# A change to a kernel

A Trainium2 kernel in raw Bass. Each change is traced through the code before it is run; then its result is given, and at the end why.

## The inputs

From the reference program:

~~~python
D_MODEL = 1024
BATCH = 1
SEQ = 256
DEPTH = 2
D_CONV = D_MODEL
CONV_GROUPS = 8
SHORT_CONV_K = 3
D_RNN = D_MODEL
RNN_HEADS = 4
RNN_HEAD_DIM = D_RNN // RNN_HEADS
RNN_CONV_K = 4
LRU_C = 8.0
N_BRANCH = 2
D_FF = 2816
D_IN = 3 * D_CONV + 2 * D_RNN + N_BRANCH * D_MODEL
SPLITS = (D_CONV, 2 * D_CONV, 3 * D_CONV, 3 * D_CONV + D_RNN, 3 * D_CONV + 2 * D_RNN)
ALPHA = (2.0 * DEPTH) ** 0.25
BETA = (8.0 * DEPTH) ** -0.25
LN_EPS = 1e-5
DEPTH_2 = 1
CHUNK = 64
QBLK = 128
EPS = 1e-6
REC_HEADS = 4
REC_DK = 128
REC_DV = 128
REC_W = REC_HEADS * REC_DV
ATT_HEADS = 8
ATT_DH = 64
ATT_W = ATT_HEADS * ATT_DH
IDX_HEADS = 8
IDX_DIM = 64
TOPK_MAX = 256
NUM_BUCKETS = 32
MAX_DISTANCE = 128
N_GROUPS = 4
EXPERTS_PER_GROUP = 4
N_EXPERTS = N_GROUPS * EXPERTS_PER_GROUP
TOP_K_EXPERTS = 2
D_EXPERT = 512
MIX_W = REC_W + ATT_W
D_IN_2 = int(sum(IN_SIZES))
IN_OFFSETS = tuple(int(o) for o in np.cumsum(IN_SIZES)[:-1])
_drawn_inputs = setup_inputs
def setup_inputs(seed=0):
    out = dict(first_inputs(seed))
    for name, value in second_inputs(seed + 1).items():
        if name != "x":
            out[name + "_2"] = value
    return out
def setup_inputs(seed=0):
    import zlib
    import numpy as np
    out = dict(_drawn_inputs(seed))
    spreads = {}
    factors = {'b_merge': 2.964,
     'rg_b': 6.037,
     'norm1_g_2': 3.137,
     'norm2_g_2': 8.0,
     'lb_logits_2': 8.0,
     'rec_out_g_2': 8.0,
     'q_norm_g_2': 8.0,
     'k_norm_g_2': 8.0,
     'idx_k_norm_g_2': 3.952,
     'idx_k_norm_b_2': 4.735,
     'attn_out_g_2': 8.0,
     'b_rg_2': 8.0,
     'b_re_2': 42.444}
    for name, (base, spread) in spreads.items():
        noise = np.random.default_rng([zlib.crc32(name.encode()), seed]).standard_normal(out[name].shape)
        drawn = base * np.exp(spread * noise) if base else spread * noise
        out[name] = __import__('jax').numpy.asarray(drawn.astype(out[name].dtype))
    for name, factor in factors.items():
        out[name] = (out[name] * factor).astype(out[name].dtype)
    return out
~~~

## The kernel

This version passes the check below. Parts that the changes do not touch are left out, as marked.

~~~python
from contextlib import ExitStack
import numpy as np
import concourse.bass as bass
from concourse import mybir
F32 = mybir.dt.float32
F32R = mybir.dt.float32r
U8 = mybir.dt.uint8
U32 = mybir.dt.uint32
I32 = mybir.dt.int32
ALU = mybir.AluOpType
ACT = mybir.ActivationFunctionType
AX_X = mybir.AxisListType.X
AX_XY = mybir.AxisListType.XY
P = 128
T = 256
TT = T // P
D = 1024
KD = D // P
DEPTH = 2
D_FF = 2816
FFN_STEPS = D_FF // 256
HEADS = 4
# ... lines 23 to 25 left out
RING = 3
UNIT = 2048
# ... lines 28 to 33 left out
UNITS_LAYER = OFF_FFN2 + UNITS_FFN
# ... lines 35 to 38 left out
OFF_WOUT2 = 16
UNITS_2 = 20
UNITS = DEPTH * UNITS_LAYER + UNITS_2
# ... lines 42 to 79 left out
GATHER_BANKS = [(5, 6, 7), (2, 3, 4)]
# ... lines 81 to 83 left out
V_SC, V_RC, V_RCB, V_BM, V_RGB, V_A, NVEC = 0, 3, 7, 8, 10, 12, 13
# ... lines 85 to 87 left out
PROJ_UNITS = [u for u in HALF if u[0] != "gates"]
BANK_USES = [len(PROJ_UNITS[b::4]) for b in range(4)]
MERGE = [(kind, q) for kind in ("conv", "rnn", "wo") for q in range(4)]
ADA_PIECES = 12
# ... lines 92 to 98 stand in the diff
TAKEN = 3.3e38
A_HEADS = 8
A_DH = 64
LEVELS = 8
# ... lines 103 to 126 left out
    for before, (g, u, _) in zip(steps, steps[1:]):
# ... lines 128 to 158 left out
def at(base_round, offset):
    return base_round + offset // RING, offset % RING
def build(nc, t, out):
    ctx = ExitStack()
    with ctx:
        def sb(name, shape, dt=F32, scope=ctx):
            return scope.enter_context(nc.sbuf_tensor(name, shape, dt))
        def sem(name):
            return ctx.enter_context(nc.semaphore(name))
        raw = sb("raw", [P, RING, UNIT])
        whi = sb("whi", [P, RING, UNIT], F32R)
        wlo = sb("wlo", [P, RING, UNIT], F32R)
        x = sb("x_sb", [P, TT, D])
        xT = sb("xT", [P, KD, 2, T], F32R)
        xThi, xTlo = (xT[:, :, part, :] for part in range(2))
# ... lines 174 to 176 left out
        zero_w = sb("zero_w", [P, P], F32R)
# ... lines 178 to 188 left out
        eps = sb("eps", [P, 2])
# ... lines 190 to 197 left out
        def bank(b, a=0, e=512):
            return ps[:, b * 512 + a:b * 512 + e]
        def banks(b, n):
            return ps[:, b * 512:(b + n) * 512]
        def halves(b, n=1):
            return banks(b, n).rearrange("p (c t) -> p c t", t=T)
# ... lines 204 to 242 left out
        gate = sb("gate", [P, TT, 512], F32, b2)
        qk = sb("qk", [P, TT, 1024], F32, b2)
        av = sb("av", [P, TT, 512], F32, b2)
        iqT = sb("iqT", [P, 4, T], F32, b2)
        ikT = sb("ikT", [P, T], F32, b2)
        ikd = sb("ikd", [P, TT, P], F32, b2)
        cat = sb("cat", [P, TT, D], F32, b2)
        outg = sb("outg", [P, 1024], F32, b2)
        qkg = sb("qkg", [P, 4, A_DH], F32, b2)
        small = sb("small", [P, KD, 72], F32, b2)
        iw = sb("iw", [P, TT, 8], F32, b2)
        nrm = sb("nrm", [P, 4, 32], F32, b2)
# ... lines 255 to 257 left out
        xsq = nrm[:, 0, 0:4].rearrange("p (i h) -> p i h", i=TT)
        spares = nrm[:, 0, 4:7]
        rec_scope = ExitStack()
        levels = sb("levels", [P, LEVELS, P], U8, rec_scope)
        qT = sb("qT", [P, HEADS, T], F32, rec_scope)
        fT = sb("fT", [P, HEADS, T], F32, rec_scope)
        kT = sb("kT", [P, HEADS, T], F32, rec_scope)
# ... lines 265 to 270 stand in the diff
        att_scope = ExitStack()
        score = sb("score", [P, 2, T], F32, att_scope)
        hank = sb("hank", [P, A_HEADS, T], F32, att_scope)
        qkT = sb("qkT", [P, 8, T], F32, att_scope)
        lg = sb("lg", [P, A_HEADS, T], F32, att_scope)
        araw = qkT[:, 0:2, :].rearrange("p m t -> p (m t)")
        asum = lg[:, 0:4, :].rearrange("p h t -> p (h t)")
        asq = qkT[:, 2:6, :].rearrange("p (i m) t -> p i (m t)", i=TT)
        pT = qk[:, :, :].rearrange("p k (h t) -> p k h t", h=A_HEADS)
# ... lines 280 to 293 left out
        before = sort2[:, 0:8, :].rearrange("p a b -> p (a b)")
# ... lines 295 to 302 left out
        slot = sb("slot", [P, TT, 2], F32, route)
# ... lines 304 to 354 left out
        hi_done = sem("hi_done")
        lo_done = sem("lo_done")
        used = sem("used")
# ... lines 358 to 378 left out
        x_done = sem("x_done")
# ... lines 380 to 405 left out
        ev = {name: sem(name) for name in (
            "mod_ps mod "
            "gain1_in block2_in gain2_in table_in hank_in router_in rel_out "
            "ss1 std1 x2 ss2 std2 half2 h1_free "
            "evac lvl_ready lvl_ps rec_in recv_ps rec_sq rec_ss rec_std "
            "ik_ps ik_mv ik_std ik_norm ikT_ps ikT qk_ss qk_std qk_norm qkT_ps qkT "
# ... lines 412 to 420 left out
        BASE = ROUND_2
        N_H1, N_CAT, N_H2 = 3 * DEPTH, 3 * DEPTH + 1, 3 * DEPTH + 2
# ... lines 423 to 425 left out
        SPAN = [P, T]
# ... lines 427 to 442 left out
        def unit_split(eng, p):
            eng.wait_ge(lo_done, RING + UNITS + p + 1)
# ... lines 445 to 451 left out
        def pos(h):
            return h % 2 * 4 + h // 2
        def spans(i):
            return banks(4 - 4 * i, 2 + 2 * i).rearrange("p (h s) -> p h s", s=SPAN[i])
        def prob_banks(i):
            return banks(4 - 4 * i, 2 + 2 * i)
# ... lines 458 to 462 left out
        def sp_block2(sp):
            for p in range(6 * EXPERTS):
                q, j = UNIT_OF[p]
                if p < RING:
                    sp.wait_ge(lo_done, UNITS - (UNITS - 1 - p) % RING + RING)
# ... lines 468 to 471 left out
                elif p == 5:
                    sp.wait_ge(x_done, 4 * N_H2 + 4)
# ... lines 474 to 482 left out
                src = t["experts"][bass.ds(e * 6 + j, 1), :, :]
                sp.dma_start(raws[p % RAWS], src.rearrange("o p n -> p (o n)")).then_inc(expert_loaded(p)[0], 16)
# ... lines 485 to 490 left out
        def pool_block2(pool):
# ... lines 492 to 497 left out
            loads += [(qkg[:, n, :], t[name].partition_broadcast(P)) for n, name in
                      enumerate(("q_norm_g_2", "k_norm_g_2", "idx_k_norm_g_2", "idx_k_norm_b_2"))]
            assert len(loads) == BLOCK2_LOADS
            for dst, src in loads:
                pool.dma_start(dst, src).then_inc(ev["block2_in"], 16)
            pool.wait_ge(ev["h1_free"], 1)
            pool.dma_start(lnrow[:, 0, :], t["norm2_g_2"].partition_broadcast(P)).then_inc(ev["gain2_in"], 16)
# ... lines 505 to 516 stand in the diff
            pool.dma_start(rbias[:, 0:4], t["b_rg_2"].partition_broadcast(P)).then_inc(ev["router_in"], 16)
            pool.dma_start(rbias[:, 4:20], t["b_re_2"].partition_broadcast(P)).then_inc(ev["router_in"], 16)
            pool.dma_start(before[:, :], t["c_before"]).then_inc(ev["tables_in"], 16)
            pool.dma_start(iota[:, :], t["c_iota"].partition_broadcast(P)).then_inc(ev["tables_in"], 16)
# ... lines 521 to 527 left out
            pool.dma_start(t["yd"][FAR_SLOT:FAR_SLOT + 1, :].rearrange("o (p c) -> (o p) c", c=P),
                           zero_w[0:KD, :].bitcast(F32)).then_inc(ev["zero_row"], 16)
# ... lines 530 to 540 left out
        def pe_block2(pe, cols_unit, tokens_unit, rows_unit, high_products, low_products, keep_busy, weights_ready):
            mm = nc.tensor.matmul
# ... lines 543 to 559 left out
            for i in range(TT):
                for b in range(2):
                    pe.wait_ge(x_done, N_H1 * 4 + (2 * i + b + 1))
# ... lines 563 to 567 left out
            def first_in_unit():
# ... lines 569 to 578 left out
                last.then_inc(used, 1)
            def level(n):
                pe.wait_ge(ev["lvl_ready"], n + 1)
# ... lines 582 to 587 left out
                for head in range(HEADS):
                    if n == LEVELS:
                        last = mm(bank(b, head * P, (head + 1) * P), k[:, head, 0:P], q[:, head, P:T], start=True, stop=True)
                        continue
                    for i in range(TT):
                        c = (head * 2 + i) * P
# ... lines 594 to 606 stand in the diff
                if u == 3:
                    pe.wait_ge(ev["table_in"], 32)
                    mm(ps[0:A_HEADS, 5 * 512:5 * 512 + HANK], table[:, HANK:], table[:, 0:HANK], start=True,
                       stop=True).then_inc(ev["rel_ps"], 1)
                    pe.wait_ge(ev["block2_in"], 16 * BLOCK2_LOADS)
                    for i in range(TT):
                        for k in range(KD):
                            for part in range(2):
                                last = mm(bank(6 + i, 0, 72), hilo[part][:, k, i * P:(i + 1) * P], small[:, k, :],
                                          start=k == 0 and part == 0, stop=k == KD - 1 and part == 1)
                    last.then_inc(ev["ik_ps"], 1)
                if 5 <= u < 5 + LEVELS + 1:
                    level(u - 5)
                if u == 5 + LEVELS:
# ... lines 621 to 659 stand in the diff
                    c = (4 * half + k) * P
                    last = nc.tensor.transpose(turned(b)[:, k, :], cat[:, i, c:c + P], eye[:, :])
                last.then_inc(xT_ps, 1)
            def wout(q):
                rows_unit(*at(BASE, OFF_WOUT2 + q), xThi[:, 2 * q:2 * q + 2], xTlo[:, 2 * q:2 * q + 2], q == 0, False)
# ... lines 665 to 675 left out
            def turn_probs(i, heads):
                for h in heads:
                    if i == 1:
                        pe.wait_ge(ev["exp1"], h + 1)
                    for kb in range(i + 1):
                        c = (kb * A_HEADS + h) * P
                        last = nc.tensor.transpose(prob_banks(i)[:, c:c + P], logits(i)[:, h, kb * P:(kb + 1) * P], eye[:, :])
                last.then_inc(ev[f"lg_ps{i}"], 1)
            def weigh(i, heads):
                for h in heads:
                    for kb in range(i + 1):
                        head = h % 4 * 2 + h // 4
# ... lines 688 to 705 stand in the diff
            pe.wait_ge(ev["att_sq"], 1)
            wout(0)
            wout_part(1, 0, 0)
            wout_part(1, 0, 1)
# ... lines 710 to 713 left out
            ins.then_inc(used, 1)
            pe.wait_ge(ev["pT1"], 1)
            weigh(1, range(0, 4))
            pe.wait_ge(x_done, 4 * N_CAT + 3)
# ... lines 718 to 721 left out
            pe.wait_ge(xTlo_done, 4 * N_CAT + 3)
# ... lines 723 to 725 left out
            pe.wait_ge(x_done, 4 * N_CAT + 4)
            turn_cat(3)
            wout_part(3, 0, 1).then_inc(y0_done, 1)
            pe.wait_ge(xTlo_done, 4 * N_CAT + 4)
            wout_part(2, 1, 0)
            wout_part(2, 1, 1).then_inc(used, 1)
            wout_part(3, 1, 0).then_inc(y0_done, 1)
            wout_part(3, 1, 1).then_inc(used, 1)
            keep_busy(H2_FILL)
            for i in range(TT):
                for b in range(2):
                    pe.wait_ge(x_done, N_H2 * 4 + (2 * i + b + 1))
# ... lines 738 to 760 left out
            mm(bank(6, 32, 48), ones[:, :], both[:, 1, :], start=False, stop=True).then_inc(ev["rank_ps"], 1)
            idle(PLACE_FILL)
            def gather(c, group):
                q, pair, part = 8 * c + group, group // 2, group % 2
# ... lines 765 to 776 left out
            def product(q, j):
# ... lines 778 to 794 left out
                last.then_inc(used, 1)
            def first_product():
# ... lines 797 to 808 left out
                last.then_inc(used, 1)
# ... lines 810 to 827 left out
            def outputs(q, j):
# ... lines 829 to 849 left out
                last.then_inc(used, 1)
# ... lines 851 to 902 left out
        def act_block2(act, turn, split_xT, silu, hid_hi):
            act_fn = nc.scalar.activation
            def rms_root(name):
                act.wait_ge(ev[f"ss{name}"], 1)
                act_fn(std[:, :, 0], var[:, :, 0], ACT.Sqrt).then_inc(ev[f"std{name}"], 1)
            def modulation(r, b):
                act.wait_ge(ev["mod_ps"], r + 1)
                act_fn(mod[:, 2048 * r:2048 * r + 2048], banks(b, 4), ACT.Copy).then_inc(ev["mod"], 1)
            modulation(0, 0)
            turn(FFN_LAST, UNITS_FFN - 1)
            modulation(1, 4)
            rms_root("1")
            modulation(2, 0)
            split_xT(N_H1)
# ... lines 917 to 924 stand in the diff
                if u < 2:
                    ins = act_fn(qT[:, 2 * c:2 * c + 2, :], src, ACT.Silu)
                elif u < 4:
                    ins = act_fn(fT[:, 2 * c:2 * c + 2, :], src, ACT.Tanh, scale=0.5)
                elif u < 6:
                    ins = act_fn(gate[:, :, cs], src, ACT.Silu)
                elif u < 8:
                    ins = act_fn(vtok[:, :, cs], src, ACT.Copy)
                elif u < 12:
                    o = (u - 8) * T
                    act_fn(qk[:, :, o:o + T], src, ACT.Copy)
                    if u == 8:
                        act.wait_ge(ev["rel_out"], 16)
# ... lines 938 to 945 stand in the diff
                if u == 3:
                    act.wait_ge(ev["rel_ps"], 1)
                    act_fn(relv, ps[0:A_HEADS, 5 * 512:5 * 512 + HANK], ACT.Copy).then_inc(ev["rel"], 1)
                    act.wait_ge(ev["rel"], 1)
                    act.dma_start(t["scratch"], relv).then_inc(ev["rel_out"], 16)
                elif u == 4:
                    act.wait_ge(ev["ik_mv"], 1)
                    act_fn(std[:, :, 0], mv[:, :, 1], ACT.Sqrt, bias=eps[:, 1:2]).then_inc(ev["ik_std"], 1)
# ... lines 954 to 981 stand in the diff
                act_fn(xThi[:, 4 * half:4 * half + 4, i * P:(i + 1) * P], turned(b), ACT.Copy).then_inc(xThi_done, 1)
            def exps(i):
                act.wait_ge(ev[f"lg{i}"], 1)
                for h in range(A_HEADS):
                    c = A_HEADS * i + h
                    if (i, h) == (1, A_HEADS // 2):
                        act.wait_ge(ev["lg1"], 2)
                    ins = act_fn(logits(i)[:, h, :], logits(i)[:, h, :], ACT.Exp, bias=soft[:, 0, c:c + 1],
                                 accum_out=soft[:, 1, c:c + 1])
                    if i == 1:
                        ins.then_inc(ev["exp1"], 1)
# ... lines 993 to 1015 stand in the diff
            act.wait_ge(ev["att_ss"], 2)
            act_fn(nrm[:, 1, 24:32], nrm[:, 0, 24:32], ACT.Sqrt, bias=eps[:, 1:2]).then_inc(ev["att_std"], 1)
            cat_hi(3)
            def stream_squares(i, a, b):
                act_fn(asum[:, a:b], x[:, i, a:b], ACT.Square, accum_out=xsq[:, i, a // 512:a // 512 + 1]).then_inc(ev["ss2"], 1)
# ... lines 1021 to 1023 left out
            act_fn(std[:, 0, :], xsq[:, 0, 0:1], ACT.Sqrt, bias=eps[:, 1:2], scale=1.0 / D).then_inc(ev["std2"], 1)
            def expert_hi(p):
                if p < RING:
                    act.wait_ge(used, UNITS - (UNITS - 1 - p) % RING)
# ... lines 1028 to 1030 left out
                act_fn(splits[p % SPLITS][0], raws[p % RAWS], ACT.Copy).then_inc(hi_done, 1)
# ... lines 1032 to 1036 left out
            act_fn(std[:, 1, :], xsq[:, 1, 1:2], ACT.Sqrt, bias=mv[:, 1, 0:1], scale=1.0 / D).then_inc(ev["std2"], 1)
            act.wait_ge(ev["router_in"], 64)
            act_fn(rwhi[:, :, :], rw[:, :, :], ACT.Copy).then_inc(ev["rw_hi"], 1)
            split_xT(N_H2)
            act.wait_ge(ev["routeT_ps"], 1)
            act_fn(rlogT[:, :], ps[0:20, 4 * 512:4 * 512 + T], ACT.Copy).then_inc(ev["routeT"], 1)
            act_fn(h2split[0], cat[:, :, :], ACT.Copy).then_inc(ev["h2_hi"], 1)
# ... lines 1044 to 1046 left out
            act_fn(rt[:, :, 32:33], rt[:, :, 32:33], ACT.Exp).then_inc(ev["rexp2"], 1)
# ... lines 1048 to 1052 left out
            def select(c, pair):
                q = 8 * c + 2 * pair
                act.wait_ge(xT_ps, XT_DONE + q + 1)
                src = bank(GATHER_BANKS[c][q % 8 % 3]).rearrange("p (k t) -> p k t", k=2)
                act_fn(xsel[:, 0, 2 * pair:2 * pair + 2, c * BATCH:(c + 1) * BATCH], src, ACT.Copy).then_inc(xThi_done, 1)
            def columns(q):
# ... lines 1059 to 1062 left out
                for n, m, width in BLOCKS_OF[q]:
# ... lines 1064 to 1068 left out
                    act_fn(xcur(n), xsel[:, :, :, bass.ds(offset, width)], ACT.Copy).then_inc(ev["xcur"], 1)
            def gate_rows(n):
# ... lines 1071 to 1076 left out
                act_fn(rows_of[m][0], bank(G_BANK[m]), ACT.Silu if width == SLOTS else ACT.Copy).then_inc(silu_done, 1)
            def up_rows(n):
# ... lines 1079 to 1084 left out
                act_fn(rows_of[m][1], bank(U_BANK[m]), ACT.Copy).then_inc(ev["ucopy"], 1)
            def turned_hidden(n):
# ... lines 1087 to 1094 left out
                act_fn(hT_of[m][0].rearrange("p f s -> p (f s)"), bank(T_BANK[m]), ACT.Copy).then_inc(hhi_done, 1)
            def rows_out(n):
# ... lines 1097 to 1100 left out
                if width == SLOTS:
                    act_fn(ybuf[:, n % 2, 0:512], bank(Y_BANK[m]), ACT.Copy).then_inc(ev["y_left"], 1)
                else:
                    act_fn(ybuf[0:LIGHT, n % 2, :], banks(Y_BANK[m], 2)[LIGHT:, :], ACT.Copy).then_inc(ev["y_left"], 1)
# ... lines 1105 to 1112 left out
            for q in range(EXPERTS + 1):
# ... lines 1114 to 1131 left out
                else:
                    act.wait_ge(ev["shareT_ps"], 1)
                    act_fn(share[:, :, :, :].rearrange("p n i s -> p (n i s)"), bank(5), ACT.Copy).then_inc(ev["shareT"], 1)
                if q == EXPERTS:
                    act.wait_ge(ev["weighed"], 1)
                    unit_split(act, expert_unit(EXPERTS - 2, 4))
                    for i in range(TT):
                        act.wait_ge(back[i], 32)
                        act_fn(raw[:, 2, i * D:(i + 1) * D], raw[:, i, 0:D], ACT.Identity,
                               scale=rt[:, i, 33:34]).then_inc(ev["first_w"], 1)
# ... lines 1142 to 1146 left out
        def dve_block2(dve, pieces, turn, split_xT, hid_lo, refine):
# ... lines 1148 to 1150 left out
            def head_norms(count, n):
                v.tensor_scalar(nrm[:, 3, 0:count], nrm[:, 0, 0:count], 1.0 / n, RMS_EPS, ALU.mult, ALU.add)
                dve.drain()
                refine(nrm[:, 2, 0:count], nrm[:, 1, 0:count], nrm[:, 3, 0:count], newt[:, 0:count])
            def modulate(shift):
                refine(rstd[:, :, 0], std[:, :, 0], var[:, :, 0], newt[:, 0:TT])
                for i in range(TT):
# ... lines 1158 to 1161 left out
                    for cs in pieces(i):
                        v.tensor_tensor(cat[:, i, cs], cat[:, i, cs], row(mod, shift)[:, cs],
                                        ALU.add).then_inc(x_done, 2 - i)
# ... lines 1165 to 1199 left out
            def decays(n):
# ... lines 1201 to 1205 left out
                if n == LEVELS:
                    v.memset(tick[:, :], 0.0).then_inc(ev["lvl_ready"], 1)
                    return
                shape = [P, f.shape[1], h]
                v.tensor_tensor(s[:, :, 0, :], s[:, :, 0, :], f[:, :, 1, h - 1:h].to_broadcast(shape),
                                ALU.mult).then_inc(ev["lvl_ready"], 1)
# ... lines 1212 to 1218 stand in the diff
                    dve.wait_ge(ev["ik_ps"], 1)
                    for i in range(TT):
                        v.bn_stats(stats[:, i, 0, :], bank(6 + i, 0, A_DH))
                        v.tensor_scalar(iw[:, i, :], bank(6 + i, A_DH, 72), float(np.float32(A_HEADS ** -0.5)),
                                        A_DH ** -0.5, ALU.mult, ALU.mult)
# ... lines 1224 to 1227 left out
                if n == 0:
                    dve.wait_ge(ev["evac"], 4)
# ... lines 1230 to 1236 left out
                    ins.then_inc(ev["lvl_ready"], 1)
# ... lines 1238 to 1252 left out
                    v.tensor_copy(ikd[:, :, A_DH:], ikd[:, :, 0:A_DH]).then_inc(ev["ik_norm"], 1)
                elif 0 < n <= LEVELS:
                    dve.wait_ge(ev["lvl_ps"], n)
                    select(n - 1)
                    decays(n)
                if 8 <= u < 12:
                    dve.wait_ge(ev["evac"], u + 1)
# ... lines 1260 to 1286 stand in the diff
                v.tensor_scalar(sc, rl[:, 0, :], iw[:, i, 0:1], None, ALU.mult)
                dve.drain()
# ... lines 1289 to 1301 stand in the diff
                    v.match_replace(out=sc, in_to_replace=top8[:, :], in_values=sc, imm_value=-TAKEN)
                    dve.drain()
                v.tensor_scalar(sc, sc, -(BIG + TAKEN) / 2, -1.0e30, ALU.is_gt, ALU.mult)
                dve.drain()
            def mask(i):
                dve.wait_ge(ev[f"lg{i}_ps"], 1)
                n = SPAN[i]
                step = A_HEADS // (i + 1)
                for h in range(0, A_HEADS, step):
                    hs, cs = slice(h, h + step), slice(A_HEADS * i + h, A_HEADS * i + h + step)
                    v.tensor_tensor(logits(i)[:, hs, :], spans(i)[:, hs, :],
                                    score[:, i:i + 1, 0:n].to_broadcast([P, step, n]), ALU.add)
                    dve.drain()
                    v.tensor_reduce(soft[:, 2, cs], logits(i)[:, hs, :], AX_X, ALU.max)
                    dve.drain()
                    v.tensor_scalar(soft[:, 0, cs], soft[:, 2, cs], -1.0, None, ALU.mult).then_inc(ev[f"lg{i}"], 1)
            def cat_lo(j):
                half, i, b = CAT_TURNS[j]
                dve.wait_ge(xThi_done, 4 * N_CAT + j + 1)
                ks, sl = slice(4 * half, 4 * half + 4), slice(i * P, (i + 1) * P)
                v.tensor_tensor(xTlo[:, ks, sl], turned(b), xThi[:, ks, sl].bitcast(F32), ALU.subtract).then_inc(xTlo_done, 1)
            def shares(i):
# ... lines 1324 to 1326 left out
                else:
                    dve.wait_ge(ev["exp1"], A_HEADS)
# ... lines 1329 to 1334 left out
            def mean_square(i):
                ns, cs = slice(16 + 8 * i, 24 + 8 * i), slice(A_HEADS * i, A_HEADS * i + A_HEADS)
                v.scalar_tensor_tensor(nrm[:, 0, ns], nrm[:, 0, ns], 1.0 / A_DH, soft[:, 0, cs], ALU.mult,
                                       ALU.mult).then_inc(ev["att_ss"], 1)
            def first_mean_square():
                shares(0)
                head_squares(0)
# ... lines 1342 to 1358 stand in the diff
                dve.wait_ge(ev["att_std"], i + 1)
                refine(nrm[:, 2, ns], nrm[:, 1, ns], nrm[:, 3, ns], newt[:, 0:8])
                v.tensor_tensor(nrm[:, 2, ns], nrm[:, 2, ns], soft[:, 2, cs], ALU.mult)
                dve.drain()
            def att_rows(i):
# ... lines 1364 to 1370 left out
                v.tensor_tensor(cat[:, i, 512:], cat[:, i, 512:], outg[:, 512:], ALU.mult).then_inc(x_done, 1)
# ... lines 1372 to 1374 left out
            for kb in range(2):
                ins = v.tensor_copy(pT[:, kb, 0:4].rearrange("p h t -> p (h t)"), bank(2 * kb))
            ins.then_inc(ev["pT1"], 1)
            att_rows(0)
# ... lines 1379 to 1384 stand in the diff
            dve.drain()
            mean_square(1)
            dve.drain()
# ... lines 1388 to 1394 left out
            def stream_part(i, a, b):
# ... lines 1396 to 1398 left out
                v.tensor_tensor(x[:, i, cs], x[:, i, cs], cat[:, i, cs], ALU.add).then_inc(ev["x2"], 1)
# ... lines 1400 to 1402 left out
            def h2_rows(i):
                v.scalar_tensor_tensor(cat[:, i, :], x[:, i, :], rstd[:, i, 0:1], lnrow[:, 1, :], ALU.mult, ALU.mult)
                dve.drain()
                for cs in pieces(i):
                    v.tensor_tensor(cat[:, i, cs], cat[:, i, cs], row(mod, 3)[:, cs], ALU.add).then_inc(x_done, 2 - i)
# ... lines 1408 to 1417 left out
            dve.wait_ge(used, UNITS)
# ... lines 1419 to 1429 left out
            v.tensor_tensor(rwlo[:, :, :], rw[:, :, :], rwhi[:, :, :].bitcast(F32), ALU.subtract).then_inc(ev["rw_split"], 1)
            split_xT(N_H2)
            def expert_lo(p):
# ... lines 1433 to 1435 left out
                v.tensor_tensor(splits[p % SPLITS][1], raws[p % RAWS], splits[p % SPLITS][0].bitcast(F32),
                                ALU.subtract).then_inc(lo_done, 1)
# ... lines 1438 to 1455 left out
            v.tensor_tensor(R(8, 12), rlog[:, :, 0:4], four(R(0, 1)), ALU.subtract).then_inc(ev["rexp_in"], 1)
# ... lines 1457 to 1470 left out
            v.tensor_tensor(R(32, 33), R(2, 3), R(1, 2), ALU.subtract).then_inc(ev["rexp2_in"], 1)
# ... lines 1472 to 1479 left out
            def h2_lo(half):
                cs = slice(512 * half, 512 * half + 512)
                v.tensor_tensor(h2split[1][:, :, cs], cat[:, :, cs], h2split[0][:, :, cs].bitcast(F32),
                                ALU.subtract).then_inc(ev["h2_lo"], 1)
# ... lines 1484 to 1593 left out
            def select(c, pair):
                q = 8 * c + 2 * pair + 1
                dve.wait_ge(xT_ps, XT_DONE + q + 1)
                src = bank(GATHER_BANKS[c][q % 8 % 3]).rearrange("p (k t) -> p k t", k=2)
                v.tensor_copy(xsel[:, 1, 2 * pair:2 * pair + 2, c * BATCH:(c + 1) * BATCH], src).then_inc(xTlo_done, 1)
# ... lines 1599 to 1610 left out
            def weights():
# ... lines 1612 to 1620 left out
                v.tensor_tensor(R(33, 35), R(33, 35), R(3, 4).to_broadcast([P, TT, 2]), ALU.mult).then_inc(ev["weighed"], 1)
# ... lines 1622 to 1649 left out
            def turned_hidden(n):
# ... lines 1651 to 1653 left out
                if width == SLOTS:
                    dve.wait_ge(hhi_done, FFN_DONE + n + 1)
                    v.tensor_tensor(lo.rearrange("p f s -> p (f s)"), bank(T_BANK[m]),
                                    hi.rearrange("p f s -> p (f s)").bitcast(F32), ALU.subtract).then_inc(hlo_done, 1)
# ... lines 1658 to 1669 left out
                v.tensor_tensor(both[:, 1], product, both[:, 0].bitcast(F32), ALU.subtract).then_inc(hlo_done, 1)
# ... lines 1671 to 1746 left out
        def _(sp):
            def load(rnd, slot):
                sp.wait_ge(lo_done, unit_no(rnd, slot) + 1)
# ... lines 1750 to 1760 left out
        def _(pool):
            for l in range(DEPTH):
                for v, name, n in ((V_SC, "sc_w", 3), (V_RC, "rc_w", 4), (V_RCB, "rc_b", 1), (V_BM, "b_merge", 2),
                                   (V_RGB, "rg_b", 2), (V_A, "a_param", 1)):
                    src = t[name][l:l + 1]
                    src = src.rearrange("o g (k c) -> (o g k) c", c=P) if len(src.shape) == 3 \
                        else src.rearrange("o (k c) -> (o k) c", c=P)
                    pool.dma_start(vrows[v * KD:(v + n) * KD, l, :], src).then_inc(const_in, 16)
# ... lines 1769 to 1791 left out
        def _(pe):
            def weights_ready(rnd, slot):
                pe.wait_ge(lo_done, unit_no(rnd, slot) + 1 + RING)
            def cols_unit(rnd, slot, xh, xl, outs):
# ... lines 1796 to 1803 left out
                last.then_inc(used, 1)
# ... lines 1805 to 1813 left out
            def wide_unit(rnd, slot, b):
# ... lines 1815 to 1818 left out
                last.then_inc(used, 1)
            def first_unit(rnd, slot, n):
# ... lines 1821 to 1831 left out
                last.then_inc(used, 1)
# ... lines 1833 to 1842 left out
            def first_half_unit(rnd, slot, outs):
# ... lines 1844 to 1847 left out
                last.then_inc(used, 1)
            def first_turned_unit(rnd, slot, b, n):
# ... lines 1850 to 1865 left out
                low_products(slot, 1, range(KD), outs[1], True).then_inc(used, 1)
# ... lines 1867 to 1869 left out
            def tokens_unit(rnd, slot, xh, xl, b):
                weights_ready(rnd, slot)
                for i in range(TT):
                    o = bank(b, i * T, (i + 1) * T)
                    for k in range(KD):
                        wh, wl = whi[:, slot, k * 256:(k + 1) * 256], wlo[:, slot, k * 256:(k + 1) * 256]
                        h, lo = xh[:, k, i * P:(i + 1) * P], xl[:, k, i * P:(i + 1) * P]
                        nc.tensor.matmul(o, h, wh, start=k == 0, stop=False)
                        nc.tensor.matmul(o, h, wl, start=False, stop=False)
                        last = nc.tensor.matmul(o, lo, wh, start=False, stop=k == KD - 1)
                last.then_inc(used, 1)
# ... lines 1881 to 1897 left out
            def last_rows(units, parts, before, third_first):
                def part(j, bank_no):
# ... lines 1900 to 2041 left out
        def _(act):
# ... lines 2043 to 2048 left out
            def turn(base, o):
                split(*at(base, o + RING))
# ... lines 2051 to 2061 left out
            def rest_of(u, base, o):
                act.wait_ge(used, unit_no(*at(base, o)) + 1)
                src = banks(2 * u, 2).rearrange("p (c part t) -> p c part t", part=2, t=T)[:, :, 1, :]
# ... lines 2065 to 2105 left out
            for l in range(DEPTH):
# ... lines 2107 to 2111 left out
                with act.Fori(0, 2) as hf:
# ... lines 2113 to 2116 left out
                    for u, (name, a) in enumerate(HALF):
                        turn(base, u)
                        if name == "gates":
                            for c in range(4):
                                act_fn(tt_[:, c, :], halves(4, 4)[:, 4 + c, :], ACT.Tanh, bias=now[:, V_RGB + 1, c:c + 1],
                                       scale=0.5)
                            act.drain()
                            for c in range(4):
                                ins = act_fn(tt_[:, c, :], tt_[:, c, :], ACT.Tanh, bias=now[:, V_A, c:c + 1],
                                             scale=now[:, V_A, c:c + 1])
                            ins.then_inc(t_done, 1)
                            for c in range(4):
                                ins = act_fn(gin[:, c, :], halves(4, 4)[:, c, :], ACT.Tanh, bias=now[:, V_RGB, c:c + 1],
                                             scale=0.5)
# ... lines 2131 to 2137 left out
                        src, free = proj(name, a)
                        if name == "x_r":
# ... lines 2140 to 2142 left out
                            for jt in range(2):
                                c = 2 * a + jt
                                ins = act_fn(xc[:, c, :], xrp[:, jt, 0:T], ACT.Identity,
                                             bias=now[:, V_RCB, c:c + 1], scale=now[:, V_RC, c:c + 1])
# ... lines 2147 to 2184 left out
        def _(dve):
# ... lines 2186 to 2201 left out
            def turn(base, o):
                split(*at(base, o + RING))
# ... lines 2204 to 2299 left out
            def ada_piece(l, piece, parity, before):
                dve.drain()
                dve.wait_ge(ada_in[parity], l * (16 * ADA_PIECES // 2) + before * 16 + 16)
                part = mod[:, bass.ds(piece * 512, 512)]
# ... lines 2304 to 2431 left out
            for l in range(DEPTH):
# ... lines 2433 to 2440 left out
                with dve.Fori(0, 2) as hf:
# ... lines 2442 to 2449 left out
                    for u, (name, a) in enumerate(HALF):
# ... lines 2451 to 2460 left out
                        src, free = proj(name, a)
# ... lines 2462 to 2575 left out
~~~

## The check

Each version is built for the chip and then run in the instruction-level simulator with its race detector on. The run must end, and the outputs must be finite and agree with the reference within bounds. A version can fail by a data race, a semaphore race, a deadlock, NaN or inf, wrong values, a read of memory that it has not written, or a refusal by the build. The simulator fills memory that was never written with NaN and refuses most reads of bytes that still belong to an earlier tile.

## Change 1, to the kernel above

~~~diff
--- before.py
+++ after.py
@@ -92,7 +92,7 @@
 ADA_STEPS = {0: (None, None), 1: (0, None), 2: (1, None), 3: (2, 3), 4: (4, None), 5: (5, 6), 6: (7, None), 7: (8, 9),
              8: (10, None), 9: (11, None), 10: (None, None)}
 NCONST = 6 * DEPTH + 2
-IN2_COLS = [0, 256, 512, 768, 1536, 1792, 1024, 1280, 2048, 2304, 2560, 2816, 3072, 3328, 3584, 3840]
+IN2_COLS = [0, 256, 512, 768, 1536, 1792, 1024, 1280, 2048, 2304, 2560, 2816, 3584, 3840, 3072, 3328]
 BLOCK2_LOADS = 9
 TOPK = 64
 BIG = 3.0e38
@@ -265,6 +265,7 @@
         suf = sb("suf", [P, HEADS, T], F32, rec_scope)
         qdT = sb("qdT", [P, HEADS, T], F32, rec_scope)
         kdT = sb("kdT", [P, HEADS, T], F32, rec_scope)
+        sb("below_amat", [P, 256], F32, rec_scope)
         amat = sb("amat", [P, 2 * HEADS, P], F32, rec_scope)
         across = sb("across", [P, HEADS, P], F32, rec_scope)
         rec_scope.close()
@@ -505,12 +506,30 @@
             pool.dma_start(table[:, 0:HANK], t["c_onehot"]).then_inc(ev["table_in"], 16)
             pool.dma_start(table[:, HANK:], t["rel_bias_2"]).then_inc(ev["table_in"], 16)
             pool.wait_ge(ev["rel_out"], 16)
-            pool.wait_ge(ev["rec_in"], 1)
+            pool.wait_ge(ev["lvl_ready"], LEVELS + 1)
             sc = t["scratch"]
             pool.dma_start(hank[:, :, :], bass.AP(tensor=sc.tensor, offset=sc.offset, ap=[[1, P], [HANK, A_HEADS], [1, T]])
                            ).then_inc(ev["hank_in"], 16)
+            def low_part(u):
+                rnd, slot = at(BASE, u)
+                pool.wait_ge(lo_done, RING + rnd * RING + slot)
+                pool.wait_ge(hi_done, rnd * RING + slot + 1)
+                nc.gpsimd.tensor_tensor(wlo[:, slot, :], raw[:, slot, :], whi[:, slot, :].bitcast(F32),
+                                        ALU.subtract).then_inc(lo_done, 1)
+            pool.wait_ge(ev["qk_norm"], 1)
+            for i in range(TT):
+                for half in range(2):
+                    part = qk[:, i, 512 * half:512 * half + 512].rearrange("p (m c) -> p m c", c=A_DH)
+                    ins = nc.gpsimd.tensor_tensor(part, part, qkg[:, half:half + 1, :].to_broadcast([P, A_HEADS, A_DH]), ALU.mult)
+                ins.then_inc(ev["qk_norm"], 1)
+            for i in range(TT):
+                nc.gpsimd.tensor_tensor(gate[:, i, :], gate[:, i, :], outg[:, 0:512], ALU.mult)
+            low_part(OFF_WOUT2)
+            pool.drain()
             pool.wait_ge(ev["rec_scaled"], 1)
             nc.gpsimd.tensor_tensor(cat[:, :, 0:512], cat[:, :, 0:512], gate[:, :, :], ALU.mult).then_inc(x_done, 2)
+            low_part(OFF_WOUT2 + 1)
+            low_part(OFF_WOUT2 + 2)
             pool.wait_ge(x_done, 4 * N_CAT + 4)
             pool.dma_start(rw[:, :, 0:4], t["w_rg_2"].rearrange("o (k p) n -> p (o k) n", p=P)).then_inc(ev["router_in"], 16)
             pool.dma_start(rw[:, :, 4:20], t["w_re_2"].rearrange("o (k p) n -> p (o k) n", p=P)).then_inc(ev["router_in"], 16)
@@ -594,13 +613,13 @@
                         sl = slice(i * P, (i + 1) * P)
                         last = mm(banks(b, 2)[:, c:c + P], k[:, head, sl], q[:, head, sl], start=True, stop=True)
                 last.then_inc(ev["lvl_ps"], 1)
-            for u in range(16):
+            for u in range(14):
                 if u >= EVAC_HOLD:
                     pe.wait_ge(ev["evac"], u - EVAC_HOLD + 1)
                 b = u % EVAC_HOLD
                 if u == 0:
                     first_in_unit()
-                elif u < 4 or u >= 14:
+                elif u < 4 or u >= 12:
                     cols_unit(*at(BASE, u), xThi, xTlo, [bank(b, 0, T), bank(b, T)])
                 else:
                     tokens_unit(*at(BASE, u), xThi, xTlo, b)
@@ -621,39 +640,47 @@
                     for i in range(TT):
                         last = nc.tensor.transpose(bank(5, i * P, (i + 1) * P), ikd[:, i, :], eye[:, :])
                     last.then_inc(ev["ikT_ps"], 1)
+            def head_rows(h):
+                return slice(64 * (h % 2), 64 * (h % 2) + 64)
             pe.wait_ge(ev["rec_in"], 1)
+            pe.wait_ge(ev["ikT"], 1)
+            pe.wait_ge(ev["evac"], 14)
+            for i in range(TT):
+                for h in range(A_HEADS):
+                    last = mm(spans(i)[:, pos(h), :], iqT[head_rows(h), h // 2, i * P:(i + 1) * P],
+                              ikT[head_rows(h), 0:SPAN[i]], start=True, stop=True)
+                last.then_inc(ev[f"sc{i}_ps"], 1)
             for head in range(HEADS):
                 hs = slice(head * P, (head + 1) * P)
                 mm(bank(6)[:, hs], amat[:, 2 * head, :], vtok[:, 0, hs], start=True, stop=True)
                 mm(bank(7)[:, hs], amat[:, 2 * head + 1, :], vtok[:, 1, hs], start=True, stop=False)
                 last = mm(bank(7)[:, hs], across[:, head, :], vtok[:, 0, hs], start=False, stop=True)
             last.then_inc(ev["recv_ps"], 1)
-            def head_rows(h):
-                return slice(64 * (h % 2), 64 * (h % 2) + 64)
-            pe.wait_ge(ev["ikT"], 1)
-            pe.wait_ge(ev["evac"], 16)
-            for i in range(TT):
-                for h in range(A_HEADS):
-                    last = mm(spans(i)[:, pos(h), :], iqT[head_rows(h), h // 2, i * P:(i + 1) * P],
-                              ikT[head_rows(h), 0:SPAN[i]], start=True, stop=True)
-                last.then_inc(ev[f"sc{i}_ps"], 1)
             LAST_IN_BANK = [[max(h for h in range(A_HEADS) if pos(h) * SPAN[i] // 512 == b) for b in range(2 + 2 * i)]
                             for i in range(TT)]
             def bias(i):
-                pe.wait_ge(ev[f"relu{i}"], 1)
                 for b in range(2 + 2 * i):
-                    mm(bank(4 - 4 * i + b), zero_w[:, :], xT[:, 0].rearrange("p a t -> p (a t)"), start=True, stop=False)
+                    mm(bank(4 - 4 * i + b), zero_w[:, :], zero_w[:, :].unsqueeze(1).to_broadcast([P, 4, P]), start=True, stop=False)
                 for h in range(A_HEADS):
                     mm(spans(i)[:, pos(h), :], flip[:, :], hank[:, h, T - SPAN[i]:T], start=False, stop=False)
-            pe.wait_ge(ev["hank_in"], 16)
-            bias(0)
-            pe.wait_ge(ev["qk_norm"], 1)
             pe.wait_ge(ev["relu1"], 1)
             for i in range(TT):
+                pe.wait_ge(ev["qk_norm"], 2 + i)
                 for k in range(8):
                     last = nc.tensor.transpose(xT_banks(i)[:, k, :], qk[:, i, k * P:(k + 1) * P], eye[:, :])
             last.then_inc(ev["qkT_ps"], 1)
+            pe.wait_ge(ev["relu0"], 1)
+            pe.wait_ge(ev["hank_in"], 16)
+            bias(0)
             pe.wait_ge(ev["qkT"], 1)
+            def attend(i):
+                for h in range(A_HEADS):
+                    last = mm(spans(i)[:, pos(h), :], qkT[head_rows(h), h // 2, i * P:(i + 1) * P],
+                              qkT[head_rows(h), 4 + h // 2, 0:SPAN[i]], start=False, stop=h in LAST_IN_BANK[i])
+                last.then_inc(ev[f"lg{i}_ps"], 1)
+            attend(0)
+            for u in range(2):
+                tokens_unit(*at(BASE, 14 + u), xThi, xTlo, u)
             def turn_cat(j):
                 half, i, b = CAT_TURNS[j]
                 for k in range(4):
@@ -688,18 +715,14 @@
                         last = mm(bank(AV_BANK[i], h * A_DH, (h + 1) * A_DH), pT[:, kb, h, :],
                                   av[:, kb, head * A_DH:(head + 1) * A_DH], start=kb == 0, stop=kb == i)
                 return last
-            for i in range(TT):
-                for h in range(A_HEADS):
-                    last = mm(spans(i)[:, pos(h), :], qkT[head_rows(h), h // 2, i * P:(i + 1) * P],
-                              qkT[head_rows(h), 4 + h // 2, 0:SPAN[i]], start=False, stop=h in LAST_IN_BANK[i])
-                last.then_inc(ev[f"lg{i}_ps"], 1)
-                if i == 0:
-                    bias(1)
-                    pe.wait_ge(x_done, 4 * N_CAT + 2)
-                    turn_cat(0)
-                    turn_cat(1)
             pe.wait_ge(ev["exp0"], 1)
             turn_probs(0, range(A_HEADS))
+            pe.wait_ge(x_done, 4 * N_CAT + 2)
+            turn_cat(0)
+            turn_cat(1)
+            pe.wait_ge(ev["evac"], 16)
+            bias(1)
+            attend(1)
             pe.wait_ge(xTlo_done, 4 * N_CAT + 2)
             pe.wait_ge(ev["pT0"], 1)
             weigh(0, range(A_HEADS)).then_inc(ev["av0_ps"], 1)
@@ -917,8 +940,11 @@
             def root(dst, src, count, n, event):
                 act_fn(nrm[:, dst, 0:count], nrm[:, src, 0:count], ACT.Sqrt, bias=eps[:, 1:2],
                        scale=1.0 / n).then_inc(ev[event], 1)
-            for u in range(16):
-                turn(BASE, u)
+            for u in range(14):
+                if u < 13:
+                    turn(BASE, u)
+                else:
+                    act.wait_ge(used, UNITS - UNITS_2 + u + 1)
                 src = halves(u % EVAC_HOLD)
                 c = u % 2
                 cs = slice(c * T, (c + 1) * T)
@@ -938,8 +964,6 @@
                     elif u > 9:
                         act.wait_ge(ev["qk_ss"], u - 9)
                     ins = act_fn(squares[:, u % 2, :].rearrange("p (i c) -> p i c", i=TT), src, ACT.Square)
-                elif u < 14:
-                    ins = act_fn(av[:, :, cs], src, ACT.Copy)
                 else:
                     ins = act_fn(iqT[:, 2 * c:2 * c + 2, :], src, ACT.Copy)
                 ins.then_inc(ev["evac"], 1)
@@ -954,28 +978,33 @@
                 elif u == 12:
                     act.wait_ge(ev["qk_ss"], 4)
                     root(1, 0, 32, A_DH, "qk_std")
-                elif u == 14:
-                    act.wait_ge(ev["ikT_ps"], 1)
-                    act_fn(ikT[:, :], bank(5, 0, T), ACT.Copy).then_inc(ev["ikT"], 1)
-            act.wait_ge(ev["recv_ps"], 1)
-            act_fn(cat[:, :, 512:], banks(6, 2).rearrange("p (i c) -> p i c", i=TT), ACT.Square).then_inc(ev["rec_sq"], 1)
+            act.wait_ge(ev["lvl_ps"], LEVELS + 1)
+            act_fn(across[:, :, :].rearrange("p a t -> p (a t)"), bank(4 + 2 * (LEVELS % 2)), ACT.Copy).then_inc(ev["rec_in"], 1)
+            act.wait_ge(ev["ikT_ps"], 1)
+            act_fn(ikT[:, :], bank(5, 0, T), ACT.Copy).then_inc(ev["ikT"], 1)
             for i in range(TT):
                 act.wait_ge(ev[f"sc{i}_ps"], 1)
                 act_fn(logits(i), spans(i), ACT.Relu).then_inc(ev[f"relu{i}"], 1)
-                if i == 0:
-                    act.wait_ge(ev["rec_ss"], 1)
-                    root(1, 0, 8, P, "rec_std")
+            act.wait_ge(ev["recv_ps"], 1)
+            act_fn(cat[:, :, 512:], banks(6, 2).rearrange("p (i c) -> p i c", i=TT), ACT.Square).then_inc(ev["rec_sq"], 1)
             act.wait_ge(ev["qkT_ps"], 1)
             for i in range(TT):
                 ins = act_fn(qkT[:, :, i * P:(i + 1) * P], xT_banks(i), ACT.Copy)
             ins.then_inc(ev["qkT"], 1)
-            act.wait_ge(ev["rec_norm"], 1)
-            for i in range(TT):
-                for h in range(HEADS):
-                    c = HEADS * i + h
-                    ins = act_fn(cat[:, i, h * P:(h + 1) * P], bank(6 + i, h * P, (h + 1) * P), ACT.Identity,
-                                 scale=nrm[:, 2, c:c + 1])
-            ins.then_inc(ev["rec_scaled"], 1)
+            act.wait_ge(ev["rec_ss"], 1)
+            root(1, 0, 8, P, "rec_std")
+            turn(BASE, 13)
+            def attention_values(u):
+                act.wait_ge(used, UNITS - UNITS_2 + u + 1)
+                act_fn(av[:, :, (u - 14) * T:(u - 13) * T], halves(u - 14), ACT.Copy).then_inc(ev["evac"], 1)
+            def scale_rec():
+                act.wait_ge(ev["rec_norm"], 1)
+                for i in range(TT):
+                    for h in range(HEADS):
+                        c = HEADS * i + h
+                        ins = act_fn(cat[:, i, h * P:(h + 1) * P], bank(6 + i, h * P, (h + 1) * P), ACT.Identity,
+                                     scale=nrm[:, 2, c:c + 1])
+                ins.then_inc(ev["rec_scaled"], 1)
             def cat_hi(j):
                 half, i, b = CAT_TURNS[j]
                 act.wait_ge(xT_ps, 4 * N_CAT + j + 1)
@@ -993,23 +1022,26 @@
                 if i == 0:
                     ins.then_inc(ev["exp0"], 1)
             act_fn(spare[:, :], eps[:, 0:1], ACT.Exp)
+            exps(0)
+            attention_values(14)
+            scale_rec()
+            attention_values(15)
+            act.wait_ge(ev["lg_ps0"], 1)
+            act_fn(pT[:, 0:1].rearrange("p k h t -> p (k h t)"), prob_banks(0), ACT.Copy).then_inc(ev["pT0"], 1)
             cat_hi(0)
             cat_hi(1)
-            exps(0)
-            act.wait_ge(ev["lg_ps0"], 1)
-            act_fn(pT[:, 0:1].rearrange("p k h t -> p (k h t)"), prob_banks(0), ACT.Copy).then_inc(ev["pT0"], 1)
+            turn(BASE, 14)
+            turn(BASE, 15)
             act.wait_ge(ev["av0_ps"], 1)
             act_fn(araw[:, :], bank(AV_BANK[0]), ACT.Copy)
             act_fn(asq[:, 0, :], bank(AV_BANK[0]), ACT.Square).then_inc(ev["att_sq"], 1)
+            exps(1)
+            turn(BASE, OFF_WOUT2)
             act_fn(spares[:, 0:1], eps[:, 0:1], ACT.Sqrt)
             act.wait_ge(ev["att_ss"], 1)
             act_fn(nrm[:, 1, 16:24], nrm[:, 0, 16:24], ACT.Sqrt, bias=eps[:, 1:2]).then_inc(ev["att_std"], 1)
-            act_fn(spares[:, 1:2], eps[:, 0:1], ACT.Exp)
-            turn(BASE, OFF_WOUT2)
-            exps(1)
             act.wait_ge(ev["lg_ps1"], 4)
             act_fn(pT[:, 0, 4:8].rearrange("p h t -> p (h t)"), bank(1), ACT.Copy).then_inc(ev["pT1_b"], 1)
-            act_fn(spares[:, 2:3], eps[:, 0:1], ACT.Sqrt)
             cat_hi(2)
             act.wait_ge(ev["av1_ps"], 1)
             act_fn(asq[:, 1, :], bank(AV_BANK[1]), ACT.Square).then_inc(ev["att_sq"], 1)
@@ -1212,7 +1244,7 @@
                 dve.drain()
                 v.tensor_tensor(f[:, :, 1, :], f[:, :, 1, :], f[:, :, 0, h - 1:h].to_broadcast(shape), ALU.mult)
                 dve.drain()
-            for u in range(16):
+            for u in range(13):
                 turn(BASE, u)
                 n = u - 4
                 if u == 3:
@@ -1260,27 +1292,14 @@
                     sums = nrm[:, 0, 0:32].rearrange("p (i m) -> p i m", i=TT)[:, :, 4 * (u - 8):4 * (u - 8) + 4]
                     v.tensor_reduce(sums, squares[:, u % 2, :].rearrange("p (i m c) -> p i m c", i=TT, c=A_DH), AX_X,
                                     ALU.add).then_inc(ev["qk_ss"], 1)
-                elif u == 13:
-                    dve.wait_ge(ev["qk_std"], 1)
-                    head_norms(32, A_DH)
-                    qkf = qk[:, :, :].rearrange("p i c -> p (i c)").rearrange("p (m c) -> p m c", c=A_DH)
-                    v.tensor_tensor(qkf, qkf, nrm[:, 2, 0:32].unsqueeze(2).to_broadcast([P, 32, A_DH]), ALU.mult)
-                elif u == 14:
-                    dve.wait_ge(ev["lvl_ps"], LEVELS + 1)
-                    v.tensor_copy(across[:, :, :].rearrange("p a t -> p (a t)"),
-                                  bank(4 + 2 * (LEVELS % 2))).then_inc(ev["rec_in"], 1)
-                    dve.drain()
-                    for i in range(TT):
-                        for half in range(2):
-                            part = qkf[:, 16 * i + 8 * half:16 * i + 8 * half + 8, :]
-                            ins = v.tensor_tensor(part, part, qkg[:, half:half + 1, :].to_broadcast([P, A_HEADS, A_DH]),
-                                                  ALU.mult)
-                    ins.then_inc(ev["qk_norm"], 1)
-                    for i in range(TT):
-                        v.tensor_tensor(gate[:, i, :], gate[:, i, :], outg[:, 0:512], ALU.mult)
-            dve.wait_ge(ev["rec_sq"], 1)
-            v.tensor_reduce(nrm[:, 0, 0:8].rearrange("p (i m) -> p i m", i=TT),
-                            cat[:, :, 512:].rearrange("p i (m c) -> p i m c", c=P), AX_X, ALU.add).then_inc(ev["rec_ss"], 1)
+            dve.wait_ge(ev["qk_std"], 1)
+            head_norms(32, A_DH)
+            qkf = qk[:, :, :].rearrange("p i c -> p (i c)").rearrange("p (m c) -> p m c", c=A_DH)
+            v.tensor_tensor(qkf, qkf, nrm[:, 2, 0:32].unsqueeze(2).to_broadcast([P, 32, A_DH]), ALU.mult).then_inc(ev["qk_norm"], 1)
+            def rec_sums():
+                dve.wait_ge(ev["rec_sq"], 1)
+                v.tensor_reduce(nrm[:, 0, 0:8].rearrange("p (i m) -> p i m", i=TT),
+                                cat[:, :, 512:].rearrange("p i (m c) -> p i m c", c=P), AX_X, ALU.add).then_inc(ev["rec_ss"], 1)
             def head_sums(i):
                 rl, sc = logits(i), score[:, i, 0:SPAN[i]]
                 dve.wait_ge(ev[f"relu{i}"], 1)
@@ -1289,13 +1308,13 @@
                 for h in range(1, A_HEADS):
                     v.scalar_tensor_tensor(sc, rl[:, pos(h), :], iw[:, i, h:h + 1], sc, ALU.mult, ALU.add)
                     dve.drain()
-            def choose(i, between=None):
+            def choose(i, between):
                 n = SPAN[i]
                 sc = score[:, i, 0:n]
                 v.memset(score[0:64, i, n - 64:n], -BIG)
                 dve.drain()
                 for n8 in range(TOPK // 8):
-                    if between and n8 == 6:
+                    if n8 == 4:
                         between()
                     v.max(top8[:, :], sc)
                     dve.drain()
@@ -1342,17 +1361,19 @@
                 dve.drain()
                 mean_square(0)
                 dve.drain()
+            def recurrent_lo():
+                cat_lo(0)
+                cat_lo(1)
             head_sums(0)
+            choose(0, rec_sums)
+            mask(0)
             dve.wait_ge(ev["rec_std"], 1)
             head_norms(8, P)
             v.memset(tick[:, :], 0.0).then_inc(ev["rec_norm"], 1)
-            choose(0)
-            mask(0)
             head_sums(1)
-            cat_lo(0)
-            cat_lo(1)
-            choose(1, first_mean_square)
+            choose(1, recurrent_lo)
             mask(1)
+            first_mean_square()
             def att_scale(i):
                 ns, cs = slice(16 + 8 * i, 24 + 8 * i), slice(A_HEADS * i, A_HEADS * i + A_HEADS)
                 v.tensor_scalar(nrm[:, 3, ns], nrm[:, 0, ns], RMS_EPS, None, ALU.add)
@@ -1379,6 +1400,7 @@
             dve.wait_ge(ev["lg_ps1"], 4)
             v.tensor_copy(pT[:, 1, 4:8].rearrange("p h t -> p (h t)"), bank(3)).then_inc(ev["pT1"], 1)
             shares(1)
+            dve.wait_ge(lo_done, RING + UNITS - 1)
             turn(BASE, OFF_WOUT2)
             cat_lo(2)
             head_squares(1)
~~~

### Trace

1. The diff hunk by hunk.
 - IN2_COLS: the last two pairs of column offsets swap (units 12-13 now 3584/3840, 14-15 now 3072/3328).
 - `below_amat`: 256 fp32 (1 KiB per partition) before `amat` in `rec_scope`.
 - Pool: the `hank` DMA waits `lvl_ready`; new `low_part` (raw, whi, wlo, `lo_done`), `qk` by `qkg`, `gate` by `outg`, a drain.
 - PE: 14 units, then scores (banks 0-5), recurrent values (6-7), `qk` transposes, `bias(0)`, `attend(0)`, units 14-15, `turn_probs(0)`, `turn_cat`, `bias(1)`, `attend(1)`. The zeroing rhs becomes a broadcast of `zero_w`.
 - ACT: takes over `across`/`rec_in`; `av` evacuations, `scale_rec`, the turns and the exps move.
 - DVE: 13 turns, `qk_norm` after the loop, `rec_sums` and `cat_lo` as `between`, `first_mean_square` after `mask(1)`, a wait on `lo_done` before the last turn.

2. Column order. Units 12 and 13 use `cols_unit` (`u < 4 or u >= 12`), and ACT's `else` writes `iqT[:, 2*c:2*c+2]` with c = 0, 1. Units 14 and 15 use `tokens_unit(..., u)` into banks 0 and 1, copied to `av` at columns 0 and 256 from `halves(0)` and `halves(1)`. The old 14-15 block is now 12-13, so contents and layout agree.

3. Who splits which unit? `turn(base, o)` splits unit o+3. DVE with u = 0..12 reaches unit 15; Pool takes 16, 17, 18; DVE's `turn(BASE, OFF_WOUT2)` takes 19. ACT's high parts: 0..12 reach 15, then turns 13, 14, 15, 16 give 16, 17, 18, 19. Every unit has one high and one low part.

4. Can two engines' increments of `lo_done` be confused? `weights_ready` waits `unit_no + 1 + RING`, so the count before unit U is RING+U. Pool waits exactly `RING + rnd * RING + slot`: before 16 all of DVE's fifteen-and-earlier increments have landed. Before 19, DVE waits `RING + UNITS - 1`, which is Pool's 18. The increments form one chain, so no threshold is met by alternatives. `hi_done` at U+1 follows ACT's read of raw and its write of whi. Does `hi_done` also cover wlo's previous user? The inside of `split` is left out; ACT's overwrite of whi in that slot needs the same `used` count, and Pool follows ACT.

5. `qk_norm`: DVE gives 1, Pool waits 1 and adds one after each i, PE waits 2 and 3. The increment is on the second half only. The Trainium skill's GPSIMD page says each core starts N+1 after its share of N, and an instruction completes when all eight are done; hence the second half's completion covers the first. The two halves touch different columns, each core its own partitions. Who orders `qkg`? PE waits `block2_in` at 16*9 before `ik_ps`, DVE waits `ik_ps` at u = 3, and Pool waits DVE's `qk_norm`. `outg` must be among the same loads; that list is left out. `gate` was evacuated at u = 4, 5, before DVE's `evac` wait of 12. Before `gate` is read back, `pool.drain()` stands.

6. Aliasing of the scopes in KiB. rec: levels 0-1, qT 1-5, fT 5-9, kT 9-13, suf 13-17, qdT 17-21, kdT 21-25, pad 25-26, amat 26-30, across 30-32. att: score 0-2, hank 2-10, qkT 10-18, lg 18-26. Relu into `lg` now precedes the products that read `amat`; the pad puts amat at exactly 26, where lg ends, so they are disjoint. Relu also overwrites qdT/kdT, last read by level 8; ACT has waited `lvl_ps` 9.
 Could `logits(0)` lie elsewhere, in bytes still read? Its definition is left out. Both relu results stay live at once in the old order, so it is disjoint from `logits(1)`; no printed line puts it on `amat` or `vtok`. This stays open.

7. `hank` at 2-10 covers qT, fT and the start of kT. `lvl_ready` 9 is DVE's increment at u = 12 (n = 0 gives 1, n = 1..8 the rest), after levels 0-7. Level 8 on PE may still be reading its `q`, `k`; their selection is left out, and the decayed pair at 17-25 would be clear of hank. No printed conflict.

8. PSUM walk. Level 8 uses bank 4, ikT bank 5; ACT copies both and signals `rec_in`, `ikT` before PE writes scores 0 in banks 4-5. Scores 1 in 0-3 wait `evac` 14. Recurrent values in 6-7 follow DVE's last select, ordered by `lvl_ready` 9. Transposes wait `relu1`; `bias(0)` waits `relu0`. Units 14-15 write banks 0-1 after `qkT`, which follows ACT's reads of the transposes. `bias(1)` waits `evac` 16 = 14 + 2. `turn_probs(0)` into 4-5 waits `exp0`, which follows `mask(0)`. `turn_cat` waits `x_done` +2, which follows `scale_rec`'s reads of 6-7; that its banks are 6-7 is inferred from its old place between `bias(1)` and the second logits. No concurrent pair on one bank appears.

9. xT writes: `cat_hi` overwrites xThi after `xT_ps`, and `turn_cat` stands behind units 14-15 on PE, so their reads are over. `bias(1)` no longer reads xT, which `cat_hi` may be writing by then. Its operand `zero_w[:, :].unsqueeze(1).to_broadcast([P, 4, P])` gives 512 moving columns for a 512-column bank, F32R as the weights, within the one-bank limit. The output is two-dimensional and the rhs three-dimensional; element counts agree, and whether the builder compares more than counts is not shown.

10. Deadlock, the long chain. ACT waits `lvl_ps` 9, needing DVE u = 12 only. DVE `head_sums(0)` needs relu0; `rec_sums` needs `rec_sq`, which ACT gives after `recv_ps`, with PE not waiting on DVE there. `mask(0)` needs `lg0_ps`: Pool's `qk_norm` 3, `qkT`, hank, all upstream. ACT then waits `rec_ss`, given inside `choose(0)`. `turn(BASE, 13)` precedes `exps(0)`, so Pool's `low_part(16)` advances before `rec_scaled`. `exps(0)` needs `mask(0)`; `scale_rec` needs `rec_norm`, which follows `rec_std`. Next `pT0`, `cat_hi`, DVE's `cat_lo` in `choose(1)`, while PE needs only `evac` 16 for `attend(1)`. `av0_ps` needs `xTlo_done` +2 and `pT0`. `exps(1)` needs `mask(1)`, which precedes `first_mean_square`; the latter needs `att_sq`, issued before `exps(1)`. `turn(BASE, 16)` needs `wout(0)`, whose weights Pool finished. No cycle.

11. Small reuse. ACT's root for the recurrent norm writes `nrm[:, 1, 0:8]` only after `rec_ss`, which DVE issues after `head_norms(32)` has read it. `asq`/`araw` overwrite qkT after `av0_ps`, which stands after `attend(1)` on PE. `pT` overwrites qk after `lg_ps0`, behind the transposes. `first_mean_square` and `mask(1)` use different columns of `soft` (0-7 and 8-15) where printed. Dropping two spare activations loses no result.

12. Growth of 1 KiB is in a scope later closed and overlaid; the total cannot be formed.

13. Weighing. No printed line gives a fault. The riskiest new access is relu into the attention region while PE still reads `amat`, closed by `sb("below_amat", [P, 256], F32, rec_scope)`. What stays open is unseen: the place of `logits(0)`, level 8's operands and the builder's view of the broadcast rhs. The forecast is a pass.

Verdict before the run: it passes the check (chance of passing: 71 in 100).

### Result

The version passed the check. It also gave the right result on a Trainium2 chip.

## Why change 1 passed

A near version failed with a data race:

~~~text
RaceCondition: Single-core race (core 0)
READ(gate) without proper synchronization with prior op WRITE(gate) which is Pool instruction #75, but this READ is only synchronized with Pool instructions through #74.
Prior Instruction I-1191 :  PL TensorTensor out=[dt.float32@gate_set:[[1024, 128], [1, 512]]] in=[dt.float32@gate_set:[[1024, 128], [1, 512]], dt.float32@outg_set:[[1024, 128], [1, 512]]] op=AluOpType.mult 
Current Instruction I-1197 :  PL TensorTensor out=[dt.float32@cat_set:[[2048, 128], [1024, 2], [1, 512]]] in=[dt.float32@cat_set:[[2048, 128], [1024, 2], [1, 512]], dt.float32@gate_set:[[1024, 128], [1, 1024]]] op=AluOpType.mult  update:S[x_done]+=2
~~~

From that version to this one:

~~~diff
--- before.py
+++ after.py
@@ -526,4 +526,5 @@
                 nc.gpsimd.tensor_tensor(gate[:, i, :], gate[:, i, :], outg[:, 0:512], ALU.mult)
             low_part(OFF_WOUT2)
+            pool.drain()
             pool.wait_ge(ev["rec_scaled"], 1)
             nc.gpsimd.tensor_tensor(cat[:, :, 0:512], cat[:, :, 0:512], gate[:, :, :], ALU.mult).then_inc(x_done, 2)
~~~

The most delicate place is the new Pool chain on `gate`. Two multiplies write it in place (`gate[:, i, :]` by `outg`), `low_part(OFF_WOUT2)` follows, and then one instruction reads both rows of `gate` into `cat`.

The waits in between do not cover those writes. `low_part` waits on `lo_done` and `hi_done`, and `rec_scaled` comes from ACT. Through `qk_norm`, PE's transposes and `qkT`, `rec_scaled` reaches back only to Pool's `qk` multiplies. That is likely the "through #74" of the message, with #75 the first `gate` multiply.

`pool.drain()`, placed after `low_part(OFF_WOUT2)`, closes it. The near version differs by that line alone, and its message names the pair: I-1191 writes `gate` and I-1197 reads it with `update:S[x_done]+=2`, both on Pool.

The deciding rule comes from the message: program order on Pool does not count as synchronization between a write and a later read. The Trainium skill's GPSIMD page says that consecutive Pool instructions are no barrier between cores, but the stale read it describes is of partitions that a different core wrote; here the operands all cover the same 128 partitions, so the page alone does not show a fault on the chip. The near version on a chip: not run.

In the kernel before the change DVE did the `gate` multiplies, so this Pool-to-Pool pair did not exist.

The trace in hindsight. The forecast was right. Step 5 decided it: "Before `gate` is read back, `pool.drain()` stands" is the line the near version lacks. The recounts hold: Pool splits units 16 to 18 and DVE 19, `lvl_ready` reaches 9 at u = 12, and `lg` ends at 26 KiB where `amat` begins. Step 13 ranked relu over `amat` as riskiest, and no run tests that. Steps 4, 5, 6, 7 and 8 rested partly on left-out lines (`split`, the load list, `logits`, level 8's operands, `CAT_TURNS`), and step 10 on DVE's unprinted wait for `att_sq`. The pass settles for this version the doubts over `logits(0)`, level 8's operands and the broadcast `zero_w` operand.

To carry over. When a change moves an in-place multiply onto Pool and a later Pool instruction reads the result, check for a drain or a wait that covers the multiply itself; waits on other engines' semaphores may reach back only to an earlier Pool instruction.
